# A change to a kernel

A Trainium2 kernel in raw Bass. Each change is traced through the code before it is run; then its result is given, and at the end why.

## The inputs

From the reference program:

~~~python
D_MODEL = 1024
BATCH = 1
SEQ = 512
DEPTH = 1
DEC_BATCH = 8
DEC_SEQ = 4
PAST_LEN = 2048
PAGE_SIZE = 128
HEAD_DIM = 64
D_ATT = D_MODEL
N_ATT_HEADS = D_ATT // HEAD_DIM
D_SSM = D_MODEL
N_SSM_HEADS = D_SSM // HEAD_DIM
N_SSM_GROUPS = 2
D_STATE = 128
CONV_WIDTH = 4
CONV_DIM = D_SSM + 2 * N_SSM_GROUPS * D_STATE
SSD_CHUNK = 128
D_MIX = D_ATT + D_SSM
DILATED_CONFIGS = ((128, 1), (512, 4), (2048, 16))
MAX_WINDOW = 2048
ATT_BLOCK = 128
PEER_HEADS = 8
PEER_NKEYS = 128
PEER_EXPERTS = PEER_NKEYS * PEER_NKEYS
PEER_TOPK = 16
PEER_DKEY = 256
PEER_BLOCK = 128
LN_EPS = 1e-5
RMS_EPS = 1e-5
ALPHA = (2 * DEPTH) ** 0.25
BETA = (8 * DEPTH) ** -0.25
Q_OFF = 0
K_OFF = D_ATT
V_OFF = 2 * D_ATT
Z_OFF = 3 * D_ATT
XBC_OFF = Z_OFF + D_SSM
DT_OFF = XBC_OFF + CONV_DIM
N_IN = DT_OFF + N_SSM_HEADS
kernel_name = 'hybrid_ssd_dilated_peer_step'
~~~

The reference program's inputs, by name, type and shape:

~~~text
x_prompt: float32 [1, 512, 1024]
x_sample: float32 [8, 4, 1024]
cache_k: float32 [1, 8, 2048, 16, 64]
cache_v: float32 [1, 8, 2048, 16, 64]
state_conv: float32 [1, 8, 3, 1536]
state_ssm: float32 [1, 8, 16, 64, 128]
w_in: float32 [1, 1024, 5648]
conv_w: float32 [1, 1536, 4]
conv_b: float32 [1, 1536]
dt_bias: float32 [1, 16]
a_log: float32 [1, 16]
d_skip: float32 [1, 16]
ssm_norm_g: float32 [1, 1024]
w_out: float32 [1, 2048, 1024]
ln1_g: float32 [1, 1024]
ln1_b: float32 [1, 1024]
peer_wq: float32 [1, 1024, 2048]
peer_keys: float32 [1, 2, 128, 128]
peer_u: float32 [1, 16384, 1024]
peer_v: float32 [1, 16384, 1024]
ln2_g: float32 [1, 1024]
ln2_b: float32 [1, 1024]
~~~

## The kernel

This version passes the check below. Parts that the changes do not touch are left out, as marked.

~~~python
import math
from contextlib import ExitStack
import numpy as np
import concourse.bass as bass
from concourse import mybir
F32 = mybir.dt.float32
U32 = mybir.dt.uint32
F32R = mybir.dt.float32r
I32 = mybir.dt.int32
ALU = mybir.AluOpType
ACT = mybir.ActivationFunctionType
AX = mybir.AxisListType
P = 128
D = 1024
DC = D // P
SEQ, NB, NT = 512, 8, 4
NS = NB * NT
TOK = SEQ + NS
HALF = TOK // 2
QT = SEQ // P
TILES = QT + 1
# ... lines 22 to 32 left out
PH, PK, TOPK = 8, 128, 16
# ... lines 34 to 38 left out
GRP = 4
def rows(i):
    return P if i < QT else NS
# ... lines 42 to 53 left out
def constants():
# ... lines 55 to 74 left out
    at, parts = {}, []
    n = 0
    for name, a in cols.items():
        at[name] = (n, a.shape[1])
# ... lines 79 to 81 left out
CONST_AT, CONST_TABLE, PROMPT_BIAS, SAMPLE_BIAS = constants()
# ... lines 83 to 85 left out
        self.sem, self.base, self.n = sem, 0, 0
# ... lines 87 to 98 left out
def layer(nc, t):
    ctx = ExitStack()
    with ctx:
        def sem(name):
            return ctx.enter_context(nc.semaphore(name))
        KW = 256
        overlays = []
        def overlay(at, *dims, kind=F32):
            n = len(overlays)
            with nc.sbuf_tensor(f"under{n}", [P, int(at * KW)], F32):
                with nc.sbuf_tensor(f"overlay{n}", [P, int(np.prod(dims))], kind) as tensor:
                    overlays.append((tensor, dims))
            return shaped(tensor[:, :], dims)
# ... lines 112 to 119 left out
        def cut(at, *dims):
            n = int(np.prod(dims))
            assert at * KW + n <= 206 * KW, (at, dims)
            return shaped(arena[:, int(at * KW):int(at * KW) + n], dims)
        def product(pe, out, lhs, rhs, start, stop):
            pe.matmul(out, lhs[0], rhs[0], start=start, stop=False)
            pe.matmul(out, lhs[0], rhs[1], start=False, stop=False)
            return pe.matmul(out, lhs[1], rhs[0], start=False, stop=stop)
        consts = cut(0, CONST_W)
        def const(name):
            at, w = CONST_AT[name]
# ... lines 131 to 171 left out
        bank = ctx.enter_context(nc.psum_tensor("bank", [P, 8, 512], F32))
# ... lines 173 to 196 left out
        def copy_cache(sp, side, x):
# ... lines 198 to 200 left out
            sp.dma_start(cutout(t[dst], 0), cutout(t[src], NT * D)).then_inc(copied, 16)
# ... lines 202 to 220 left out
        def act_project(act):
            for c in range(DC):
                act.wait_ge(x_in[c // 4], 16)
                act.copy(xs[0][:, c, 0:TOK], xraw[:, c]).then_inc(x_hi, 1)
            act.wait_ge(dtw_in, 32)
            act.copy(dtw[0], dtw_raw).then_inc(x_hi, 1)
            def hi(x, s, free):
                act.wait_ge(w_raw[s], x * 16 + 16)
                act.wait_ge(*free)
                act.copy(ws[0][:, s], wraw[:, s]).then_inc(w_hi, 1)
# ... lines 231 to 242 left out
        def pool_project(pool):
            pool.sem_inc(w_lo, 4)
            pool.memset(nothing, 0.0).then_inc(x_pad, 1)
            pool.wait_ge(x_pad, 1)
            for k in range(2):
                pool.tensor_copy(xs[k][:, :, TOK:], nothing.unsqueeze(1).to_broadcast([P, DC, TPAD - TOK])).then_inc(x_pad, 1)
            pool.memset(xbc[:, :, 0:3], 0.0).then_inc(zeroed, 1)
            pool.memset(dt, 0.0).then_inc(zeroed, 1)
            with pool.Fori(0, BLOCKS // 4) as x:
                for s in range(4):
                    pool.wait_ge(w_hi, x * 4 + (s + 1))
                    pool.tensor_tensor(ws[1][:, s], wraw[:, s], ws[0][:, s].bitcast(F32), ALU.subtract).then_inc(w_lo, 1)
        def dve_split_x(dve):
            for c in range(DC):
                dve.wait_ge(x_hi, c + 1)
                dve.tensor_tensor(xs[1][:, c, 0:TOK], xraw[:, c], xs[0][:, c, 0:TOK].bitcast(F32), ALU.subtract).then_inc(x_lo, 1)
            dve.wait_ge(x_hi, DC + 1)
            dve.tensor_tensor(dtw[1], dtw_raw, dtw[0].bitcast(F32), ALU.subtract).then_inc(x_lo, 1)
        def pe_project(pe):
            pe.sem_inc(feat_ready, 4)
# ... lines 263 to 290 left out
        def dve_project(dve):
            def keep(j, s, dst):
                dve.wait_ge(feat_ready, j + 5)
                dve.tensor_copy(dst.rearrange("p o (h n) -> p (o h) n", h=2),
                                bank[:, 2 * (s % 2):2 * (s % 2) + 2, 0:HALF]).then_inc(feat_kept, 1)
# ... lines 296 to 308 left out
            with dve.Fori(0, VG // 2) as x:
                for n in range(2 * TILES):
                    s, i = n // TILES, n % TILES
                    dve.wait_ge(rows_ready, x * 10 + (n + 1))
                    dve.tensor_copy(vz[0:rows(i), i, bass.ds(x * 512 + s * 256, 256)], bank[0:rows(i), 4 + n % 2, 0:2 * P]).then_inc(rows_kept, 1)
        after = {}
# ... lines 315 to 373 left out
        def silu(act, f):
# ... lines 375 to 377 left out
            act.activation(xc[:, bass.ds(f, 1)].rearrange("p o n -> p (o n)"), ctmp[:, n], ACT.Silu).then_inc(silu_done, 1)
        silu_slot = [0]
        def sp_states(sp):
# ... lines 381 to 387 left out
            sp.dma_start(t["o_vs"], vz[0:NS, QT, 0:D]).then_inc(vs_stored, 16)
# ... lines 389 to 404 left out
        def pool_stage(pool):
            pool.wait_ge(rows_ready, VG * TILES)
            def pair(p, s):
                for dst, lo in ((qst, 0), (kst, 8)):
                    pool.tensor_copy(dst[:, s], qk[:, bass.ds(p + lo, 1), 0:SEQ].rearrange("p o n -> p (o n)")).then_inc(staged, 1)
# ... lines 410 to 416 left out
        def pe_attend(pe):
            pe.sem_inc(turned, 2)
            pe.sem_inc(pv_done, 2)
# ... lines 420 to 442 left out
            with pe.Fori(0, H // 4) as pp:
                us = list(units(pp))
# ... lines 445 to 459 left out
        def dve_attend(dve):
            dve.sem_inc(s_free, 2)
            dve.sem_inc(att_kept, 2)
# ... lines 463 to 479 left out
            with dve.Fori(0, H // 4) as pp:
                dve_chain.enter(pp, 16)
                us = list(units(pp))
# ... lines 483 to 488 left out
        def act_attend(act):
            act.sem_inc(exp_done, 2)
            act.sem_inc(pt_kept, 2)
# ... lines 492 to 497 left out
            def keep(n, s, r, i, u):
# ... lines 499 to 501 left out
                act.copy(ptst[:, n % 2, 0:k], bank[:, 2 + n % 2, 0:k]).then_inc(pt_kept, 1)
            with act.Fori(0, H // 4) as pp:
                us = list(units(pp))
# ... lines 505 to 509 left out
            for n in range(2 * QT):
                i, c0 = n // 2, 4 * (n % 2)
                act.wait_ge(attT_ready, n + 1)
                act.copy(mixT[:, c0:c0 + 4, i * P:(i + 1) * P], bank[:, 6 + n % 2, :].rearrange("p (c n) -> p c n", c=4)).then_inc(attT_kept, 1)
# ... lines 514 to 525 left out
        TW = HR + 4 * NT
# ... lines 527 to 549 left out
        def dve_samples(dve):
            dve.wait_ge(zeroed, 4)
            dve.wait_ge(sbias_in, 16)
            dve.sem_inc(d_biased, 1)
            dve.sem_inc(d_out, 3)
            dve.sem_inc(d_rows, 1)
            def place_q(s, b):
                dve.wait_ge(k_used, b * DC + DC)
                for r in range(2):
                    dst = qflat[s].rearrange("p (c w) -> p c w", w=72)
                    dve.tensor_copy(dst[E * r:E * r + E, :, NT * r:NT * r + NT],
                                    qk[E * r:E * r + E, 0:DC, bass.ds(b * NT + SEQ, NT)]).then_inc(qd_ready, 1)
# ... lines 562 to 604 left out
        def act_samples(act):
            act.sem_inc(d_exp, 1)
            act.sem_inc(d_kept, 1)
# ... lines 608 to 611 left out
            def keep(b):
# ... lines 613 to 615 left out
                act.copy(ptnew[0:NT], bank[0:NT, 5, 0:ROWS]).then_inc(d_kept, 1)
            act.wait_ge(ks_turned, 1)
            act.copy(ksam[0:NS].rearrange("p (b n) -> p b n", b=2), bank[0:NS, 6:8, :]).then_inc(ks_kept, 1)
            def values_of(b0, first):
                for n, (lo, hi, dst) in enumerate(((0, 3, vring[:, 0:3]), (3, 6, vring[:, 3:6]), (6, 7, vring2))):
                    if not first:
                        act.wait_ge(v_used, b0 * KB + (hi - KB))
                    act.dma_start(dst, t["cache_v"][bass.ds(b0, 1), lo:hi].rearrange("b k p n -> p (b k) n")).then_inc(v_in[n], 16)
                if not first:
                    act.wait_ge(d_pv, b0 + 1)
                act.dma_start(vnew[0:NT], t["o_vs"][bass.ds(b0 * NT, NT)]).then_inc(vnew_in, 16)
# ... lines 627 to 638 left out
        def pe_samples(pe):
            pe.sem_inc(k_used, 2 * DC)
            pe.sem_inc(d_turned, 1)
            pe.sem_inc(d_pv, 1)
            pe.sem_inc(d_back, 1)
# ... lines 644 to 672 left out
            def turn_out(b):
                pe.wait_ge(d_rows, b + 2)
                pe.wait_ge(d_out, b * 2 + 3)
                for c in range(DC):
                    lo = c * TW - 2 * NT * (c % 4)
# ... lines 678 to 870 left out
        def act_ssd_run(act):
            act.wait_ge(d_out, 3 + 2 * NB)
            for i in range(TILES):
# ... lines 874 to 883 left out
                act_ssd.count_done(i, "b_kept", act.copy(btok[0:r], bank[0:r, 2, 0:GR * N].rearrange("p (g n) -> p g n", n=N)))
# ... lines 885 to 891 left out
                act_ssd.count_done(i, "cb_kept", act.copy(cbs[0:r, :, 0:r], bank[0:r, 2, 0:GR * r].rearrange("p (g n) -> p g n", n=r)))
# ... lines 893 to 903 left out
                act_ssd.count_done(i, "zsilu", act.activation(zs[0:r], vz[0:r, i, D:2 * D], ACT.Silu))
# ... lines 905 to 916 left out
        def dve_ssd_run(dve):
            dve.wait_ge(normg_in, 16)
            dve.wait_ge(consts_in, 96)
            for i in range(TILES):
                r = rows(i)
# ... lines 922 to 927 left out
                dve_ssd.count_done(i, "wdiff", dve.tensor_tensor(wsum[0:r], bank[0:r, 3, H:2 * H], tmpa[0:r, 0], ALU.subtract))
# ... lines 929 to 988 left out
                for g in range(GR):
                    c = slice(g * 512, (g + 1) * 512)
                    dve_ssd.count_done(i, f"n{g}", dve.scalar_tensor_tensor(yo[0:r, c], yb[0:r, c], rstd[0:r, g:g + 1], normg[0:r, c], ALU.mult, ALU.mult))
        def sp_dump5(sp):
# ... lines 993 to 1005 stand in the diff
            x, residual = hpre[0:r, s], loaded()
            step(dve.scalar_tensor_tensor(x.rearrange("p (b n) -> p b n", b=2), residual.rearrange("p (b n) -> p b n", b=2), ALPHA,
                                          product, ALU.mult, ALU.add))
            lnm["sum", n] = step.base + step.n
# ... lines 1010 to 1020 left out
            step(dve.tensor_scalar(x, x, mv[0:r, s, 0:1], mv[0:r, s, 1:2], ALU.subtract, ALU.mult))
# ... lines 1022 to 1024 left out
            step(dve.tensor_tensor(dst, x, b[0:r], ALU.add))
            lnm["out", n] = step.base + step.n
        def act_root(act, n, i):
            act.wait_ge(ln_step.sem, lnm["var", n])
            act.activation(mv[0:rows(i), n % 2, 1:2], mv[0:rows(i), n % 2, 1:2], ACT.Sqrt).then_inc(ln_root, 1)
# ... lines 1030 to 1036 stand in the diff
                if i >= 2:
                    sp.wait_ge(ln_step.sem, lnm["sum", i - 2])
# ... lines 1039 to 1051 stand in the diff
                if i:
                    turn_h(pe, i - 1)
            turn_h(pe, QT)
# ... lines 1055 to 1066 stand in the diff
            for i in range(TILES):
                def loaded(i=i):
                    dve.wait_ge(xres_in[i % 2], 16 * (i // 2 + 1))
# ... lines 1070 to 1112 stand in the diff
                pe.wait_ge(s_kept, f * 2 + 2)
                for i in range(TILES):
                    mm = pe.matmul(bank[0:rows(i), 4 + 2 * (s % 2) + i // QT, (i % QT) * P:(i % QT + 1) * P],
                                   qT[:, s % 2, i * P:i * P + rows(i)], skT[:, s % 2], start=True, stop=True)
                mm.then_inc(s_ready, 1)
            with pe.Fori(0, QF // 4) as k:
                for s in range(5):
                    if s < 4:
                        query(k * 4 + s, s)
                    if s:
# ... lines 1123 to 1134 stand in the diff
            with dve.Fori(0, QF // 4) as k:
                for s in range(4):
                    f = k * 4 + s
                    dve.wait_ge(s_ready, f + 3)
                    dve.tensor_copy(sall[:, 0:QT, bass.ds(f, 1)].rearrange("p i o n -> p i (o n)"),
# ... lines 1140 to 1161 stand in the diff
            NEGBIG = -3.0e38
            fences = []
            with dve.Fori(0, TILES) as i:
                step.enter(i, PER_TILE)
                step(dve.tensor_copy(sc, sall[:, bass.ds(i, 1)].rearrange("p o f n -> p (o f) n")))
# ... lines 1167 to 1183 left out
                top16(lambda f: sc[:, f], PK, lambda f, k: sv[:, f, K8 * k:K8 * k + K8], lambda f, k: su[:, f, K8 * k:K8 * k + K8], QF)
                step.wait(dve)
                step(dve.tensor_copy(si, su))
                v = sv.rearrange("p (h s) k -> p h s k", s=2)
                step(dve.tensor_tensor(cand, v[:, :, 0].unsqueeze(3).to_broadcast([P, PH, TOPK, TOPK]),
                                       v[:, :, 1].unsqueeze(2).to_broadcast([P, PH, TOPK, TOPK]), ALU.add))
                step.wait(dve)
                flat = cand.rearrange("p h a b -> p h (a b)")
                top16(lambda f: flat[:, f], TOPK * TOPK, lambda f, k: cv[:, f, K8 * k:K8 * k + K8],
                      lambda f, k: cu[:, f, K8 * k:K8 * k + K8], PH)
                step.wait(dve)
                step(dve.tensor_scalar(ca, cu, 4, None, ALU.logical_shift_right))
                step(dve.tensor_scalar(cb_, cu, 15, None, ALU.bitwise_and))
                step.wait(dve)
                step(dve.tensor_copy(caf[:, 0], ca))
                step(dve.tensor_copy(caf[:, 1], cb_))
                step(dve.tensor_tensor(cv2, cv, cv[:, :, 0:1].to_broadcast([P, PH, TOPK]), ALU.subtract))
# ... lines 1201 to 1203 left out
                iv = si.rearrange("p (h s) k -> p h s k", s=2)
                for side in range(2):
                    step(dve.tensor_tensor(hot, caf[:, side].unsqueeze(3).to_broadcast([P, PH, TOPK, TOPK]),
                                           const("iota")[:, 0:TOPK].unsqueeze(1).unsqueeze(1).to_broadcast([P, PH, TOPK, TOPK]), ALU.is_equal))
                    step.wait(dve)
                    step(dve.tensor_tensor(hot, hot, iv[:, :, side].unsqueeze(2).to_broadcast([P, PH, TOPK, TOPK]), ALU.mult))
                    step.wait(dve)
                    step(dve.tensor_reduce(chosen[:, side].rearrange("p (h k) -> p h k", k=TOPK), hot, AX.X, ALU.add))
                    step.wait(dve)
                dve.wait_ge(gate_exp, i + 1)
                step(dve.tensor_reduce(hsum, cv2, AX.X, ALU.add))
                step.wait(dve)
                step(dve.reciprocal(hrec, hsum))
                step.wait(dve)
                step(dve.tensor_tensor(chosen[:, 2].rearrange("p (h k) -> p h k", k=TOPK), cv2,
                                       hrec.unsqueeze(2).to_broadcast([P, PH, TOPK]), ALU.mult))
                step.wait(dve)
            step.leave(TILES)
        AHEAD = 12
# ... lines 1223 to 1235 stand in the diff
        GROUPS = PK // GRP
        def sp_up(sp):
            for s in range(4):
# ... lines 1239 to 1255 stand in the diff
                    keep(x * 4 + s, s, x)
            def keep_slab(n, s):
                sp.wait_ge(g_kept, n * GS + (GS + 2))
                sp.dma_start(t["gate"][bass.ds(n, 1)].rearrange("s p a n -> p (s a) n"), slab[s]).then_inc(slab_stored[s], 16)
            def last_rows(n, more=True):
                for s in range(4):
                    if more:
                        fetch(n * 4 + (EARLY + s + 4), s)
# ... lines 1264 to 1266 left out
            with sp.Fori(0, (SLABS - 3) // 2) as x:
                for s in range(2):
                    keep_slab(x * 2 + s, s)
                    last_rows(x * 2 + (s + 1))
            for n in range(SLABS - 3, SLABS):
                keep_slab(n, n % 2)
# ... lines 1273 to 1300 stand in the diff
                act.wait_ge(ch_turned, i + 2)
                act.copy(slotT[:, :, bass.ds(i * P, P)], bank[:, 6, 0:3 * P].rearrange("p (j n) -> p j n", j=3)).then_inc(ch_kept, 1)
            def last_rows(n, sl, more=True):
                for s in range(4):
# ... lines 1305 to 1311 stand in the diff
                                 bank[:, 4 + par, :].rearrange("p (n a) -> p n a", a=P)).then_inc(g_kept, 1)
            with act.Fori(0, (SLABS - 1) // 2) as x:
                for sl in range(2):
                    act.wait_ge(slab_stored[sl], x * 16 + 16)
# ... lines 1316 to 1339 stand in the diff
                        mm = product(pe, bank[:, 2 * (s % 2) + half, 0:HALF], [w[:, s, c] for w in us],
                                     [h[:, c, half * HALF:(half + 1) * HALF] for h in hh], c == 0, c == DC - 1)
                mm.then_inc(u_done, 1)
            with pe.Fori(0, TILES) as i:
                for n in range(AHEAD):
# ... lines 1345 to 1347 left out
                for j in range(3):
                    mm = pe.transpose(bank[:, 6, j * P:(j + 1) * P], chosen[:, j], ident)
                mm.then_inc(ch_turned, 1)
            pe.wait_ge(ch_kept, TILES + 1)
            with pe.Fori(0, SLABS) as n:
                for s in range(4):
                    up(n * 4 + (EARLY + s), s)
                    for par in range(2):
# ... lines 1356 to 1358 left out
                        for j in range(4):
                            mm = pe.matmul(bank[:, 4 + par, j * P:(j + 1) * P], hot_b[:, par, j], hot_a[:, par, j], start=True, stop=True)
                        mm.then_inc(g_done, 1)
        def dve_onehots(dve):
            dve.sem_inc(weighted, 8)
            dve.wait_ge(ch_kept, TILES + 1)
            with dve.Fori(0, TOK // 8) as x:
                for par in range(2):
                    w = x * 2 + par
                    dve.wait_ge(g_done, w + 1)
                    for j in range(4):
                        at = lambda row: slotT[:, row, bass.ds(w * 4 + j, 1)]
                        dve.tensor_scalar(hot_a[:, par, j], const("iota"), at(0), None, ALU.is_equal)
                        last = dve.tensor_scalar(hot_b[:, par, j], const("iota"), at(1), at(2), ALU.is_equal, ALU.mult)
# ... lines 1373 to 1382 stand in the diff
            sem(n) for n in ("v_hi", "v_lo", "ga_hi", "ga_lo", "weighted", "vp_done", "added", "acc_zeroed"))
        def sp_rows(sp, x, par, k):
            a = x * 8 + (par * GRP + k)
            sp.wait_ge(v_lo, a + 1)
            sp.dma_start(vraw[:, k], t["peer_v"][bass.ds(a, 1)].rearrange("a p n -> p (a n)")).then_inc(vraw_in[k], 16)
        def sp_gelus(sp, x, par):
            g = x * 2 + par
            sp.wait_ge(weighted, g * GRP + 4)
            sp.dma_start(agrp[par], t["act"][bass.ds(g, 1)].rearrange("g p k n -> p (g k) n")).then_inc(a_in[par], 16)
        def sp_gates(sp, x, par):
            g = x * 2 + par
            sp.dma_start(ggrp[par].rearrange("p (s a n) -> p s (a n)", a=GRP, n=SLAB),
                         t["gate"].rearrange("s p a n -> p s (a n)")[:, :, bass.ds(g * (GRP * SLAB), GRP * SLAB)])\
                .then_inc(gate_in[par], 16)
        def sp_first_group(sp):
            sp.wait_ge(ch_kept, TILES + 1)
            for s in range(4):
                sp.wait_ge(a_stored[s], 32)
            sp_gelus(sp, 0, 0)
            for k in range(GRP):
                sp_rows(sp, 0, 0, k)
# ... lines 1404 to 1412 stand in the diff
                for k in range(GRP):
                    sp_rows(sp, x, par, k)
            group(0, 1)
            with sp.Fori(1, GROUPS // 2) as x:
# ... lines 1417 to 1419 left out
        def pool_values_lo(pool):
            pool.wait_ge(u_done, PK)
            with pool.Fori(0, PK // 8) as x:
                for j in range(8):
# ... lines 1424 to 1429 stand in the diff
                    if k == 0:
                        act.wait_ge(vp_done, x * (2 * DC) + (par * DC + DC))
                    act.wait_ge(vraw_in[k], x * 32 + (16 * par + 16))
                    act.copy(vs[0][:, j], vraw[:, k]).then_inc(v_hi, 1)
                    act.wait_ge(weighted, x * 8 + (j + 9))
                    act.copy(ga[0][:, j], prod[:, j % 2]).then_inc(ga_hi, 1)
        def pe_values(pe):
            pe.sem_inc(vp_done, 2 * DC)
            pe.wait_ge(gelu_done, PK + 2)
            pe.wait_ge(g_kept, SLABS * GS + 2)
            with pe.Fori(0, GROUPS // 2) as x:
                for par in range(2):
                    g = x * 2 + par
                    pe.wait_ge(ga_lo, g * GRP + (GRP + 2))
                    pe.wait_ge(v_lo, g * GRP + (GRP + 4))
                    for c in range(DC):
                        pe.wait_ge(added, g * DC + (c + 5))
                        for half in range(2):
                            for k in range(GRP):
                                j = par * GRP + k
                                mm = product(pe, bank[:, 2 * (c % 4) + half, 0:HALF], [v[:, j, c * P:(c + 1) * P] for v in vs],
                                             [w[:, j, half * HALF:(half + 1) * HALF] for w in ga], k == 0, k == GRP - 1)
                        mm.then_inc(vp_done, 1)
        def dve_values(dve):
            dve.sem_inc(added, 8)
            dve.sem_inc(ga_lo, 2)
            dve.wait_ge(slab_stored[0], 16 * (2 + SLABS // 2))
            dve.wait_ge(slab_stored[1], 16 * (1 + SLABS // 2))
            dve.wait_ge(u_done, PK)
            dve.memset(acc, 0.0).then_inc(acc_zeroed, 1)
            dve.wait_ge(acc_zeroed, 1)
            def weigh(g2, par, g):
                def times(k):
# ... lines 1463 to 1465 left out
                    dve.wait_ge(ga_lo, g * GRP + (k + 1))
                    dve.tensor_tensor(prod[:, k % 2].rearrange("p (s n) -> p s n", n=SLAB),
                                      agrp[par][:, k].rearrange("p (s n) -> p s n", n=SLAB),
                                      ggrp[par].rearrange("p (s a n) -> p s a n", a=GRP, n=SLAB)[:, :, k], ALU.mult).then_inc(weighted, 1)
                def low(k):
                    dve.wait_ge(ga_hi, g * GRP + (k + 1))
                    j = par * GRP + k
                    dve.tensor_tensor(ga[1][:, j], prod[:, k % 2], ga[0][:, j].bitcast(F32), ALU.subtract).then_inc(ga_lo, 1)
                times(0)
                for k in range(1, GRP):
                    times(k)
                    low(k - 1)
                low(GRP - 1)
            def add(g2, par, g):
                for c in range(DC):
# ... lines 1481 to 1483 left out
                    dve.tensor_tensor(v, v, bank[:, 2 * (c % 4):2 * (c % 4) + 2, 0:HALF], ALU.add).then_inc(added, 1)
            weigh(0, 0, 0)
            with dve.Fori(0, GROUPS // 2 - 1) as x:
# ... lines 1487 to 1490 left out
            x = GROUPS // 2 - 1
# ... lines 1492 to 1495 left out
        def sp_final(sp):
            sp.wait_ge(vp_done, (GROUPS + 2) * DC)
            sp.dma_start(lng, t["ln2_g"]).then_inc(ln2_in, 16)
            sp.dma_start(lnb, t["ln2_b"]).then_inc(ln2_in, 16)
            for i in range(TILES):
                sp.wait_ge(ln_step.sem, lnm["out", TILES + i])
                s = (TILES + i) % 2
                sp.dma_start(t["o_y"][i * P:i * P + rows(i)], xres[0:rows(i), s]).then_inc(y_stored[s], 16)
            sp.wait_ge(y_stored[1], 48)
            sp.wait_ge(y_stored[0], 32)
        def pe_final(pe):
            pe.wait_ge(added, GROUPS * DC + 8)
            for i in range(TILES):
                if i >= 2:
                    pe.wait_ge(ln_step.sem, lnm["sum", TILES + i - 2])
                for c in range(DC):
                    mm = pe.transpose(bank[0:rows(i), 2 * (i % 2) + c // 4, (c % 4) * P:(c % 4 + 1) * P], acc[:, c, i * P:i * P + rows(i)], ident)
                mm.then_inc(o_turned, 1)
        def dve_final(dve):
            dve.wait_ge(ln2_in, 32)
            for i in range(TILES):
                def loaded(i=i):
# ... lines 1518 to 1520 left out
                    return h1[0:rows(i), i]
                layer_norm(dve, TILES + i, i, xres[0:rows(i), (TILES + i) % 2], lng, lnb, bank[0:rows(i), 2 * (i % 2):2 * (i % 2) + 2, :], loaded)
# ... lines 1523 to 1526 left out
        def _(dve):
            dve.sem_inc(feat_kept, 2)
            dve.sem_inc(rows_kept, 2)
# ... lines 1530 to 1541 left out
        def _(act):
            act.sem_inc(silu_done, 1)
# ... lines 1544 to 1552 left out
            act_final(act)
        @block.gpsimd
        def _(pool):
            pool_project(pool)
            pool_stage(pool)
# ... lines 1558 to 1564 stand in the diff
            pe_project(pe)
            pe_attend(pe)
            pe_samples(pe)
            pe_ssd_run(pe)
            pe_out(pe)
# ... lines 1570 to 1587 left out
def lay_out(a):
    f = {k: np.asarray(v) for k, v in a.items()}
    tok = np.concatenate([f["x_prompt"].reshape(SEQ, D), f["x_sample"].reshape(NS, D)], 0)
    w = f["w_in"][0]
    blocks = lambda m: m.reshape(DC, P, m.shape[1] // P, P).transpose(2, 1, 0, 3)
    qkv_z = np.concatenate([w[:, 4 * D:4 * D + XF * P], w[:, 0:2 * D], w[:, 2 * D:4 * D]], 1)
    across = lambda v: np.broadcast_to(v[None, :], (P, v.shape[0]))
    perseq = lambda m, n: m.transpose(2, 0, 1).reshape(n, P, -1).transpose(1, 0, 2)
    ins = {
        "consts": CONST_TABLE,
        "x": tok,
        "xT": tok.T.reshape(DC, P, TOK).transpose(1, 0, 2),
# ... lines 1600 to 1607 left out
        "cache_v": f["cache_v"][0][:, sample_positions()].reshape(NB, KB, P, D),
        "ssm_norm_g": across(f["ssm_norm_g"][0]),
        "state_ssm": f["state_ssm"][0].transpose(0, 3, 1, 2).reshape(NB, N, D),
        "w_out": f["w_out"][0].reshape(16, P, D).transpose(1, 0, 2),
        "ln1_g": across(f["ln1_g"][0]), "ln1_b": across(f["ln1_b"][0]),
        "peer_wq": blocks(f["peer_wq"][0]), "peer_keys": f["peer_keys"][0].transpose(2, 0, 1),
        "peer_u": f["peer_u"][0].reshape(PK, PK, DC, P).transpose(0, 3, 2, 1),
        "peer_v": f["peer_v"][0].reshape(PK, PK, D),
        "ln2_g": across(f["ln2_g"][0]), "ln2_b": across(f["ln2_b"][0]),
        "cache_k": f["cache_k"][0].reshape(NB, WIN, D), "cache_vall": f["cache_v"][0].reshape(NB, WIN, D),
    }
    return {k: np.ascontiguousarray(v) for k, v in ins.items()}
OUTS = {
    "o_kT": (P, 8, TOK), "o_conv": (P, XF, 3), "o_ext": (P, XF, NB * 7), "o_v": (SEQ, D), "o_vs": (NS, D),
    "o_hp": (N, D), "o_hs": (NB, N, D),
    "o_ks": (NB, WIN, D), "o_vsall": (NB, WIN, D), "o_y": (TOK, D),
}
def kernel(**inputs):
# ... lines 1626 to 1629 left out
    t = {k: nc.dram_tensor(k, v.shape, F32, kind="ExternalInput").ap() for k, v in ins.items()}
    t.update({k: nc.dram_tensor(k, s, F32, kind="ExternalOutput").ap() for k, s in OUTS.items()})
    t["gate"] = nc.dram_tensor("gate", (TOK // SLAB, P, PK, SLAB), F32, kind="Internal").ap()
    t["act"] = nc.dram_tensor("act", (PK // GRP, P, GRP, TOK), F32, kind="Internal").ap()
    layer(nc, t)
    r = run(nc, [ins], core_ids=[0]).results[0]
    kT = r["o_kT"].transpose(2, 1, 0).reshape(TOK, H, E)
# ... lines 1637 to 1644 left out
    return (y[:SEQ].reshape(1, SEQ, D), y[SEQ:].reshape(NB, NT, D), k_prompt, v_prompt, conv_prompt, h_prompt,
            r["o_ks"].reshape(1, NB, WIN, H, E), r["o_vsall"].reshape(1, NB, WIN, H, E), conv_sample, h_sample)
~~~

## The check

Each version is built for the chip and then run in the instruction-level simulator with its race detector on. The run must end, and the outputs must be finite and agree with the reference within bounds. A version can fail by a data race, a semaphore race, a deadlock, NaN or inf, wrong values, a read of memory that it has not written, or a refusal by the build. The simulator fills memory that was never written with NaN and refuses most reads of bytes that still belong to an earlier tile.

## Change 1, to the kernel above

~~~diff
--- before.py
+++ after.py
@@ -993,13 +993,14 @@
             for s in range(2):
                 sp.wait_ge(hn_stored[s], 16 * (NB // 2))
         wout = cut(10, 16, D)
-        h1, h1T = cut(186, TILES, D), overlay(169, DC, TOK)
+        h1 = cut(186, TILES, D)
+        hh = overlay(169, DC, TOK, kind=F32R), overlay(142, DC, TOK, kind=F32R)
         xres, lng, lnb, hpre = cut(118, 2, D), cut(126, D), cut(130, D), cut(134, 2, D)
         bst6, mv = small(784, 2, 12), small(808, 2, 2)
         LN = 8
-        wout_in, ln_in, xres_in = sem("wout_in"), sem("ln_in"), [sem(f"xres_in{s}") for s in range(2)]
+        wout_in, ln_in, xres_in = [sem(f"wout_in{g}") for g in range(4)], sem("ln_in"), [sem(f"xres_in{s}") for s in range(2)]
         mixed, ln_step, ln_root = sem("mixed"), Steps(sem("ln_step")), sem("ln_root")
-        h_turned, h_keptT = sem("h_turned"), sem("h_keptT")
+        h_turned, h_hi, h_lo = sem("h_turned"), sem("h_hi"), sem("h_lo")
         lnm = {}
         def layer_norm(dve, n, i, dst, g, b, product, loaded):
             r, s, step = rows(i), n % 2, ln_step
@@ -1030,7 +1031,7 @@
         def sp_out(sp):
             act_ssd.wait(sp, QT, "last_kept")
             for g in range(4):
-                sp.dma_start(wout[:, 4 * g:4 * g + 4], t["w_out"][:, 4 * g:4 * g + 4]).then_inc(wout_in, 16)
+                sp.dma_start(wout[:, 4 * g:4 * g + 4], t["w_out"][:, 4 * g:4 * g + 4]).then_inc(wout_in[g], 16)
             sp.dma_start(lng, t["ln1_g"]).then_inc(ln_in, 16)
             sp.dma_start(lnb, t["ln1_b"]).then_inc(ln_in, 16)
             for i in range(TILES):
@@ -1039,13 +1040,14 @@
                 sp.dma_start(xres[0:rows(i), i % 2], t["x"][i * P:i * P + rows(i)]).then_inc(xres_in[i % 2], 16)
                 copy_cache(sp, 1, 7 + i)
         def pe_out(pe):
-            pe.wait_ge(wout_in, 64)
             act_ssd.wait(pe, QT, "last_kept")
             for i in range(TILES):
                 if i >= 2:
                     pe.wait_ge(ln_step.sem, lnm["sum", i - 2])
                 for half in range(2):
                     for c in range(16):
+                        if i == 0 and half == 0 and c % 4 == 0:
+                            pe.wait_ge(wout_in[c // 4], 16)
                         mm = pe.matmul(bank[0:rows(i), 2 * (i % 2) + half, :], mixT[:, c, i * P:i * P + rows(i)],
                                        wout[:, c, half * 512:(half + 1) * 512], start=(c == 0), stop=(c == 15))
                 mm.then_inc(mixed, 1)
@@ -1055,12 +1057,19 @@
         def turn_h(pe, i):
             pe.wait_ge(ln_step.sem, lnm["out", i])
             if i:
-                pe.wait_ge(h_keptT, 2 * i)
+                pe.wait_ge(h_lo, 2 * i)
             for c in range(DC):
                 mm = pe.transpose(bank[:, 4 + c // 4, (c % 4) * P:(c % 4) * P + rows(i)], h1[0:rows(i), i, c * P:(c + 1) * P],
                                   ident[0:rows(i), 0:rows(i)])
                 if c % 4 == 3:
                     mm.then_inc(h_turned, 1)
+        def turned_h(i, k):
+            return bank[:, 4 + k, :].rearrange("p (c n) -> p c n", n=P)[:, :, 0:rows(i)]
+        def low_h(dve, i):
+            for k in range(2):
+                dve.wait_ge(h_hi, 2 * i + k + 1)
+                hi, lo = (x[:, 4 * k:4 * k + 4, i * P:i * P + rows(i)] for x in hh)
+                dve.tensor_tensor(lo, turned_h(i, k), hi.bitcast(F32), ALU.subtract).then_inc(h_lo, 1)
         def dve_out(dve):
             dve.wait_ge(ln_in, 32)
             act_ssd.wait(dve, QT, "last_kept")
@@ -1070,43 +1079,57 @@
                     dve.wait_ge(mixed, i + 1)
                     return xres[0:rows(i), i % 2]
                 layer_norm(dve, i, i, h1[0:rows(i), i], lng, lnb, bank[0:rows(i), 2 * (i % 2):2 * (i % 2) + 2, :], loaded)
+                if i:
+                    low_h(dve, i - 1)
+            low_h(dve, QT)
         def act_out(act):
             for i in range(TILES):
                 act_root(act, i, i)
                 for k in range(2):
                     act.wait_ge(h_turned, 2 * i + k + 1)
-                    act.copy(h1T[:, 4 * k:4 * k + 4, i * P:i * P + rows(i)],
-                             bank[:, 4 + k, :].rearrange("p (c n) -> p c n", n=P)[:, :, 0:rows(i)]).then_inc(h_keptT, 1)
+                    act.copy(hh[0][:, 4 * k:4 * k + 4, i * P:i * P + rows(i)], turned_h(i, k)).then_inc(h_hi, 1)
         QF = 2 * PH
-        wq, qT, skT = cut(142, 4, DC, P), cut(158, 2, TOK), cut(74, 2, P)
+        qT, skT = cut(66, 2, TOK), cut(74, 2, P)
+        uraw = [overlay(at, DC, P) for at in (75, 79, 159, 163)]
+        us = overlay(84, 4, DC, P, kind=F32R), overlay(50, 4, DC, P, kind=F32R)
+        u_in, u_hi, u_lo = [sem(f"u_in{s}") for s in range(4)], sem("u_hi"), sem("u_lo")
         sall = cut(10, TILES, QF, PK)
-        wq_in, skT_in = [sem(f"wq_in{s}") for s in range(4)], sem("skT_in")
+        skT_in = sem("skT_in")
         q_ready, q_kept, s_ready, s_kept = (sem(n) for n in ("q_ready", "q_kept", "s_ready", "s_kept"))
         sall_zeroed = sem("sall_zeroed")
         def sp_query(sp):
             sp.dma_start(skT, t["peer_keys"]).then_inc(skT_in, 16)
             for s in range(4):
-                sp.dma_start(wq[:, s], t["peer_wq"][s]).then_inc(wq_in[s], 16)
+                sp.dma_start(uraw[s], t["peer_wq"][s]).then_inc(u_in[s], 16)
+            for s in range(4):
                 copy_cache(sp, 1, 12 + s)
             with sp.Fori(1, QF // 4) as k:
                 for s in range(4):
-                    sp.wait_ge(q_ready, k * 4 + (s - 3))
-                    sp.dma_start(wq[:, s], t["peer_wq"][bass.ds(k * 4 + s, 1)].rearrange("f p c n -> p (f c) n")).then_inc(wq_in[s], 16)
+                    sp.wait_ge(u_lo, k * 4 + (s - 3))
+                    sp.dma_start(uraw[s], t["peer_wq"][bass.ds(k * 4 + s, 1)].rearrange("f p c n -> p (f c) n")).then_inc(u_in[s], 16)
+        def hi_of(act, s, q):
+            act.wait_ge(u_in[s], q * 16 + 16)
+            act.copy(us[0][:, s], uraw[s]).then_inc(u_hi, 1)
         def pool_query(pool):
+            pool.sem_inc(v_lo, 4)
             pool.wait_ge(mixed, TILES)
             pool.memset(sall[:, QT], 0.0).then_inc(sall_zeroed, 1)
+            with pool.Fori(0, (QF + PK) // 4) as x:
+                for s in range(4):
+                    pool.wait_ge(u_hi, x * 4 + (s + 1))
+                    pool.tensor_tensor(us[1][:, s], uraw[s], us[0][:, s].bitcast(F32), ALU.subtract).then_inc(u_lo, 1)
         def pe_query(pe):
-            pe.wait_ge(h_keptT, 2 * TILES)
+            pe.wait_ge(h_lo, 2 * TILES)
             pe.wait_ge(skT_in, 16)
             pe.wait_ge(ln_step.sem, lnm["out", QT])
             pe.sem_inc(s_ready, 2)
             def query(f, s):
-                pe.wait_ge(wq_in[s], (f - s) * 4 + 16)
+                pe.wait_ge(u_lo, f + 1)
                 pe.wait_ge(q_kept, f + 1)
                 for half in range(2):
                     for c in range(DC):
-                        mm = pe.matmul(bank[:, 2 * (s % 2) + half, 0:HALF], wq[:, s, c], h1T[:, c, half * HALF:(half + 1) * HALF],
-                                       start=(c == 0), stop=(c == DC - 1))
+                        mm = product(pe, bank[:, 2 * (s % 2) + half, 0:HALF], [w[:, s, c] for w in us],
+                                     [h[:, c, half * HALF:(half + 1) * HALF] for h in hh], c == 0, c == DC - 1)
                 mm.then_inc(q_ready, 1)
             def score(f, s):
                 pe.wait_ge(q_kept, f + 3)
@@ -1123,12 +1146,16 @@
                         score(k * 4 + (s - 1), s - 1)
         def act_query(act):
             act.sem_inc(q_kept, 2)
+            act.wait_ge(mixed, TILES)
+            for s in range(4):
+                hi_of(act, s, 0)
             with act.Fori(0, QF // 4) as k:
                 for s in range(4):
                     f = k * 4 + s
                     act.wait_ge(q_ready, f + 1)
                     act.wait_ge(s_ready, f + 1)
                     act.copy(qT[:, s % 2].rearrange("p (h n) -> p h n", h=2), bank[:, 2 * (s % 2):2 * (s % 2) + 2, 0:HALF]).then_inc(q_kept, 1)
+                    hi_of(act, s, k + 1)
         def dve_query(dve):
             dve.sem_inc(s_kept, 4)
             dve.wait_ge(sall_zeroed, 1)
@@ -1140,22 +1167,22 @@
                                     bank[:, 4 + 2 * (s % 2), :].rearrange("p (i n) -> p i n", n=P)).then_inc(s_kept, 1)
                     dve.tensor_copy(sall[0:NS, QT, bass.ds(f, 1)].rearrange("p o n -> p (o n)"), bank[0:NS, 5 + 2 * (s % 2), 0:P]).then_inc(s_kept, 1)
         K8 = 8
-        sc, sv = cut(75, QF, PK), cut(83, QF, TOPK)
-        su = cut(84, QF, TOPK).bitcast(U32)
-        si = cut(85, QF, TOPK)
-        cand = cut(86, PH, TOPK, TOPK)
-        cv, cu, ca = cut(94, PH, TOPK), cut(94.5, PH, TOPK).bitcast(U32), cut(95, PH, TOPK).bitcast(U32)
-        caf = cut(95.5, 2, PH, TOPK)
-        cb_ = cut(96.5, PH, TOPK).bitcast(U32)
-        hot = cut(97, PH, TOPK, TOPK)
-        chosen = cut(105, 3, PH * TOPK)
-        hsum, hrec = cut(106.5, PH), cut(106.6, PH)
-        slotT = cut(161.5, 3, TILES * P)
+        sc, sv = cut(100, QF, PK), cut(108, QF, TOPK)
+        su = cut(109, QF, TOPK).bitcast(U32)
+        si = cut(110, QF, TOPK)
+        cand = cut(111, PH, TOPK, TOPK)
+        cv, cu, ca = cut(119, PH, TOPK), cut(119.5, PH, TOPK).bitcast(U32), cut(120, PH, TOPK).bitcast(U32)
+        caf = cut(120.5, 2, PH, TOPK)
+        cb_ = cut(121.5, PH, TOPK).bitcast(U32)
+        hot = cut(122, PH, TOPK, TOPK)
+        chosen = cut(130, 3, PH * TOPK)
+        hsum, hrec = cut(131.5, PH), cut(131.6, PH)
+        slotT = cut(133, 3, TILES * P)
         TOP = 12 * QF // 2
         picked, gate_exp, ch_turned, ch_kept = sem("picked"), sem("gate_exp"), sem("ch_turned"), sem("ch_kept")
         topk = Steps(sem("topk"))
         PER_TILE = 1 + 5 * QF + 2 + 5 * PH + 5 + 2 * 3 + 3
-        cv2 = cut(107, PH, TOPK)
+        cv2 = cut(132, PH, TOPK)
         def dve_topk(dve):
             step = topk
             dve.wait_ge(s_kept, 2 * QF + 4)
@@ -1223,13 +1250,10 @@
         EARLY, SLABS = AHEAD * TILES, TOK // SLAB
         assert EARLY + SLABS * GRP == PK
         slab = [cut(10, PK, SLAB), cut(26, PK, SLAB)]
-        hh = overlay(108, DC, TOK, kind=F32R), overlay(125, DC, TOK, kind=F32R)
-        uraw, us = overlay(142, 4, DC, P), (overlay(50, 4, DC, P, kind=F32R), overlay(169, 4, DC, P, kind=F32R))
         aring = cut(66, 4, TOK)
-        hot_a, hot_b = cut(75, 2, 4, P), cut(79, 2, 4, P)
-        h_hi, h_lo = sem("h_hi"), sem("h_lo")
-        u_in, a_stored = [sem(f"u_in{s}") for s in range(4)], [sem(f"a_stored{s}") for s in range(4)]
-        u_hi, u_lo, u_done, gelu_done = (sem(n) for n in ("u_hi", "u_lo", "u_done", "gelu_done"))
+        hot_a, hot_b = cut(100, 2, 4, P), cut(104, 2, 4, P)
+        a_stored = [sem(f"a_stored{s}") for s in range(4)]
+        u_done, gelu_done = sem("u_done"), sem("gelu_done")
         hot_ready, g_done, g_kept = (sem(n) for n in ("hot_ready", "g_done", "g_kept"))
         slab_stored = [sem(f"slab_stored{s}") for s in range(2)]
         GS = SLAB // 4
@@ -1239,17 +1263,14 @@
                 sp.sem_inc(a_stored[s], 16)
             for s in range(2):
                 sp.sem_inc(slab_stored[s], 16)
-            def fetch(a, s, first=False):
-                if first:
-                    sp.wait_ge(q_ready, QF)
-                else:
-                    sp.wait_ge(u_lo, a - 3)
-                sp.dma_start(uraw[:, s], t["peer_u"][bass.ds(a, 1)].rearrange("a p c n -> p (a c) n")).then_inc(u_in[s], 16)
+            def fetch(a, s):
+                sp.wait_ge(u_lo, a + (QF - 3))
+                sp.dma_start(uraw[s], t["peer_u"][bass.ds(a, 1)].rearrange("a p c n -> p (a c) n")).then_inc(u_in[s], 16)
             def keep(a, s, g):
                 sp.wait_ge(gelu_done, a + 3)
                 sp.dma_start(t["act"][bass.ds(g, 1), :, s].rearrange("g p n -> p (g n)"), aring[:, s]).then_inc(a_stored[s], 16)
             for s in range(4):
-                fetch(s, s, True)
+                fetch(s, s)
             with sp.Fori(0, EARLY // 4) as x:
                 for s in range(4):
                     fetch(x * 4 + (s + 4), s)
@@ -1273,28 +1294,20 @@
                 if n < SLABS - 1:
                     last_rows(n + 1, n + 1 < SLABS - 1)
         def act_up(act):
-            act.wait_ge(h_keptT, 2 * TILES)
             act.wait_ge(s_ready, QF + 2)
-            for c in range(DC):
-                act.copy(hh[0][:, c], h1T[:, c]).then_inc(h_hi, 1)
             act.sem_inc(ch_kept, 1)
             act.sem_inc(gelu_done, 2)
             act.sem_inc(g_kept, 2)
-            def hi(a, s, q):
-                act.wait_ge(u_in[s], q * 16 + 16)
-                act.copy(us[0][:, s], uraw[:, s]).then_inc(u_hi, 1)
             def gelu(a, s, q):
                 act.wait_ge(u_done, a + 1)
                 act.wait_ge(a_stored[s], q * 16 + 16)
                 act.activation(aring[:, s].rearrange("p (h n) -> p h n", h=2), bank[:, 2 * (s % 2):2 * (s % 2) + 2, 0:HALF],
                                ACT.Gelu).then_inc(gelu_done, 1)
-            for s in range(4):
-                hi(s, s, 0)
             with act.Fori(0, TILES) as i:
                 for n in range(AHEAD):
                     a, q = i * AHEAD + n, i * (AHEAD // 4) + n // 4
                     gelu(a, n % 4, q)
-                    hi(a + 4, n % 4, q + 1)
+                    hi_of(act, n % 4, q + (QF // 4 + 1))
                     if n == AHEAD - 3:
                         act.wait_ge(topk.sem, i * PER_TILE + after["shifted"])
                         act.activation(cv2, cv2, ACT.Exp).then_inc(gate_exp, 1)
@@ -1305,7 +1318,7 @@
                     a, q = n * 4 + (EARLY + s), n + EARLY // 4
                     gelu(a, s, q)
                     if more:
-                        hi(a + 4, s, q + 1)
+                        hi_of(act, s, q + (QF // 4 + 1))
                     for par in range(2):
                         act.wait_ge(g_done, n * GS + (2 * s + par + 3))
                         act.copy(slab[sl][:, :, 8 * s + 4 * par:8 * s + 4 * par + 4].rearrange("p a n -> p n a"),
@@ -1316,24 +1329,13 @@
                     last_rows(x * 2 + sl, sl)
             act.wait_ge(slab_stored[(SLABS - 1) % 2], 16 * (SLABS // 2 + 1))
             last_rows(SLABS - 1, (SLABS - 1) % 2, False)
-        def pool_up(pool):
-            pool.sem_inc(v_lo, 4)
-            for c in range(DC):
-                pool.wait_ge(h_hi, c + 1)
-                pool.tensor_tensor(hh[1][:, c], h1T[:, c], hh[0][:, c].bitcast(F32), ALU.subtract).then_inc(h_lo, 1)
-            pool.wait_ge(h_lo, DC)
-            with pool.Fori(0, PK // 4) as x:
-                for s in range(4):
-                    pool.wait_ge(u_hi, x * 4 + (s + 1))
-                    pool.tensor_tensor(us[1][:, s], uraw[:, s], us[0][:, s].bitcast(F32), ALU.subtract).then_inc(u_lo, 1)
         def pe_up(pe):
             pe.sem_inc(ch_turned, 1)
             pe.sem_inc(g_done, 2)
             pe.wait_ge(q_kept, QF + 2)
             pe.wait_ge(s_kept, 2 * QF + 4)
-            pe.wait_ge(h_lo, DC)
             def up(a, s):
-                pe.wait_ge(u_lo, a + 1)
+                pe.wait_ge(u_lo, a + (QF + 1))
                 pe.wait_ge(gelu_done, a + 1)
                 for half in range(2):
                     for c in range(DC):
@@ -1373,10 +1375,10 @@
                     last.then_inc(hot_ready, 1)
         acc = cut(10, DC, TOK)
         ga = overlay(27, 8, TOK, kind=F32R), overlay(44, 8, TOK, kind=F32R)
-        agrp = [cut(at, GRP, TOK) for at in (99, 61)]
-        ggrp = [cut(at, GRP * TOK) for at in (107.5, 69.5)]
-        vraw, vs = overlay(83, 4, D), (overlay(116, 8, D, kind=F32R), overlay(148, 8, D, kind=F32R))
-        prod = overlay(180, 2, TOK)
+        agrp = [cut(at, GRP, TOK) for at in (124, 93)]
+        ggrp = [cut(at, GRP * TOK) for at in (164.5, 173)]
+        vraw, vs = overlay(108, 4, D), (overlay(61, 8, D, kind=F32R), overlay(132.5, 8, D, kind=F32R))
+        prod = overlay(181.5, 2, TOK)
         a_in, gate_in = [sem(f"a_in{s}") for s in range(2)], [sem(f"gate_in{s}") for s in range(2)]
         vraw_in = [sem(f"vraw_in{s}") for s in range(4)]
         v_hi, v_lo, ga_hi, ga_lo, weighted, vp_done, added, acc_zeroed = (
@@ -1404,9 +1406,9 @@
         def sp_values(sp):
             for s in range(2):
                 sp.wait_ge(slab_stored[s], 16 * (1 + (SLABS + 1 - s) // 2))
-            sp_gates(sp, 0, 0)
             for s in range(4):
                 sp.wait_ge(a_stored[s], 16 * (GROUPS + 1))
+            sp_gates(sp, 0, 0)
             def group(x, par):
                 sp_gelus(sp, x, par)
                 sp_gates(sp, x, par)
@@ -1424,6 +1426,8 @@
                     pool.wait_ge(v_hi, x * 8 + (j + 1))
                     pool.tensor_tensor(vs[1][:, j], vraw[:, j % GRP], vs[0][:, j].bitcast(F32), ALU.subtract).then_inc(v_lo, 1)
         def act_values(act):
+            for s in range(4):
+                act.wait_ge(a_stored[s], 16 * (GROUPS + 1))
             with act.Fori(0, GROUPS // 2) as x:
                 for j in range(8):
                     par, k = j // GRP, j % GRP
@@ -1558,7 +1562,6 @@
             pool_qdiag0(pool)
             pool_ssd_run(pool)
             pool_query(pool)
-            pool_up(pool)
             pool_values_lo(pool)
         @block.tensor
         def _(pe):
~~~

### Trace

1. Hunks in order.
   - `wout_in` becomes four semaphores. `h1T` becomes the pair `hh` at 169 and 142. `h_keptT` becomes `h_hi`/`h_lo`.
   - `pe_out` waits per group of `wout`.
   - `turn_h` waits on `h_lo`. `turned_h` and `low_h` read banks 4 and 5 from DVE. `act_out` writes `hh[0]`.
   - Query phase: `qT` moves to 66, `uraw` becomes four overlays (75, 79, 159, 163), `us` sits at 84 and 50, and `wq_in` merges into `u_in`. The pool lo loop now runs 36 trips. Query products use three passes.
   - Top-k buffers move to 100..140.5, and `hot_a`/`hot_b` to 100 and 104.
   - `fetch` and `up` counts shift by QF, and `hi_of` counts by `QF // 4`. `pool_up` disappears.
   - Value buffers move, `sp_gates(sp, 0, 0)` goes later, and `act_values` gains `a_stored` waits.

2. Weight loads. PE at i=0, half=0 waits `wout_in[c // 4]` at c=0, 4, 8, 12, each for 16. Half 1 and later tiles follow on the same queue with all four waits already passed. Each semaphore has one DMA, so no mixed count arises.

3. Could the new `low_h` close a cycle? For tile i, PE runs matmul i, then `turn_h(i-1)`, which waits `h_lo` ≥ 2(i-1).
   - i=1: `turn_h(0)` needs only out 0. ACT copies tile 0 and reaches `act_root(1)`, layer norm 1 ends, then `low_h(0)` raises `h_lo` to 2.
   - i=2: matmul 2 is issued before `turn_h(1)`, whose `h_lo` ≥ 2 comes from `low_h(0)`, placed before layer norm 2 on DVE. ACT then reaches `act_root(2)`.
   - Last: layer norm 4 ends, `low_h(3)` gives 8, `turn_h(QT)` proceeds, and `low_h(QT)` gives 10, which `pe_query` awaits.
   No cycle.

4. Do DVE and ACT collide in PSUM, which the Trainium skill's PSUM page says raises an error per bank × quadrant? DVE reads bank 4+k only after `h_hi` ≥ 2i+k+1, so ACT's copy of that bank has finished. ACT may then be in bank 5 while DVE is in bank 4: different banks. PE rewrites bank 4 for tile i after `h_lo` ≥ 2i, which covers both reads of tile i-1. The new `tensor_tensor` has one PSUM input and one SBUF input with equal shapes [P,4,r], which is legal. The elements that it reads are those the transposes wrote, since the slice ends at `rows(i)`.

5. Query placement in KiB per partition. `sall` is 10..50 (40), `us[1]` 50..66, `qT` 66..70.25, `skT` 74..75, `uraw` 75..83 and 159..167, `us[0]` 84..100, `hh[1]` 142..159, `hh[0]` 169..186, `h1` 186..206. All are disjoint. `wout` covers 10..74: pool waits `mixed` ≥ 5 before `sall` and `us[1]`, and `qT` is written after `q_ready`. `us[0]` also follows `mixed` ≥ 5.

6. Is `uraw` at 75..83 or 159..167 still in use when `sp_query` loads it? SP has passed `last_kept` and lnm sum 2, but not `mixed` for tiles 3 and 4, so a `mixT` there would race. The `mixT` placement is left out. The printed buffers of that phase (`wout` to 74, `xres` from 118) leave room for its 34 KiB at 84..118, which would put 75..83 outside. Nothing printed puts a live reader in either place.

7. Counts for `u_in`, `u_hi` and `u_lo`. Query item f uses slot f%4.
   - `hi_of(s, 0)` waits 16. In the loop, k=0 waits 32 for item 4, whose DMA waited `u_lo` ≥ 1.
   - k=3 waits 80, the fifth load of the slot, which is `fetch(s, s)` with `u_lo` ≥ 13+s. Items 12..15 had their hi copies in trip k=2, so this is reachable.
   - `up(0)` waits `u_lo` ≥ 17, which is item 16. After `gelu(0)`, q+5 = 5 gives 96, the load of a=4, whose fetch waits `u_lo` ≥ 17.
   - Total hi copies: 4 + 16 + 60 + 64 = 144, and pool runs (16+128)/4 = 36 trips of 4 = 144.
   All agree.

8. Is `us[0]` overwritten while PE or pool reads it? ACT overwrites slot s after `q_ready` ≥ f+1, or after `u_done` ≥ a+1 in `gelu`. That product itself followed `u_lo`, so pool had finished. Pool overwrites `us[1]` after that hi. The reader is closed on both sides.

9. `aring` is 66..74.5, now over `qT` as well as `skT`. ACT first writes it after `s_ready` ≥ 18 (2 initial + 16 scores), so every score read has completed.

10. Top-k layout: `sc` 100..108, `sv`/`su`/`si` to 111, `cand` 111..119, `cv` to `cb_` 119..122, `hot` 122..130, `chosen` 130..131.5, `hsum` from float 33664 and `hrec` at 33689..33697, `cv2` 132..132.5, `slotT` 133..140.5. No overlap, and none touches `us[0]` or `hh[1]`. Old owners `mixT`, `xres`, `lng`, `lnb` and `hpre` were last read before `s_kept` completed.

11. Value phase: `ga` 27..61, `vs[0]` 61..93, `agrp[1]` 93..101.5, `vraw` 108..124, `agrp[0]` 124..132.5, `vs[1]` 132.5..164.5, `ggrp` 164.5..181.5, `prod` 181.5..185.75. Disjoint, and below `h1`.

12. Early loads there. `sp_first_group` fills `agrp[0]` and `vraw` after `ch_kept` ≥ 6, when ACT has evacuated the last transpose of `chosen`; `hot`, `cv2` and the candidates precede it. It touches neither `hot_a` (100..108) nor `slotT`.
    `ggrp[0]` overlaps `uraw[3]` and `hh[0]`. SP now first waits `a_stored` ≥ 528 = 16 + 32·16, which requires gelu 127 and hence `u_done` 128.
    `vs[0]` overlaps `aring`, still read by stores after gelu. The new ACT waits for 528 on all four cover that.

13. `vs[1]` overlaps `slotT`, `hh[1]` and `uraw`. Pool waits `u_done` ≥ 128, which alone does not cover the last one-hot reads of `slotT`. It also waits `v_hi`, though, and ACT reaches that only after every `g_done`, so DVE's one-hots have been consumed. `prod` over `hh[0]` follows DVE's `u_done` wait.

14. Final phase: `lng`/`lnb` at 126..134 overlap `agrp[0]` and `vs[1]`. SP waits `vp_done` = 34·8 = 272 = 16 + 256, so all products are finished. `v_lo` still gets its 4 in `pool_query`, before any later use.

15. Weighing: counts, bank order and reuse all close. The riskiest new access is the fill of `uraw` at 75 before `mixed` completes; the printed spacing leaves room for `mixT` above it. Next is `vs[0]` over `aring`, closed by `act.wait_ge(a_stored[s], 16 * (GROUPS + 1))`. Three-pass products drop only low·low, so values should hold. The forecast is a pass.

Verdict before the run: it passes the check (chance of passing: 86 in 100).

### Result

The version passed the check.

## Why change 1 passed

A near version failed with a semaphore race:

~~~text
SemaphoreRace: PE (I-5705) waits for semaphore $170 wout_in >= 16, which can be met by SP (I-7870) (incremented it to 16) and also by SP (I-7873) (incremented it to 64): on hardware the wait may pass after either.
~~~

From that version to this one:

~~~diff
--- before.py
+++ after.py
@@ -999,5 +999,5 @@
         bst6, mv = small(784, 2, 12), small(808, 2, 2)
         LN = 8
-        wout_in, ln_in, xres_in = sem("wout_in"), sem("ln_in"), [sem(f"xres_in{s}") for s in range(2)]
+        wout_in, ln_in, xres_in = [sem(f"wout_in{g}") for g in range(4)], sem("ln_in"), [sem(f"xres_in{s}") for s in range(2)]
         mixed, ln_step, ln_root = sem("mixed"), Steps(sem("ln_step")), sem("ln_root")
         h_turned, h_hi, h_lo = sem("h_turned"), sem("h_hi"), sem("h_lo")
@@ -1032,5 +1032,5 @@
             act_ssd.wait(sp, QT, "last_kept")
             for g in range(4):
-                sp.dma_start(wout[:, 4 * g:4 * g + 4], t["w_out"][:, 4 * g:4 * g + 4]).then_inc(wout_in, 16)
+                sp.dma_start(wout[:, 4 * g:4 * g + 4], t["w_out"][:, 4 * g:4 * g + 4]).then_inc(wout_in[g], 16)
             sp.dma_start(lng, t["ln1_g"]).then_inc(ln_in, 16)
             sp.dma_start(lnb, t["ln1_b"]).then_inc(ln_in, 16)
@@ -1048,5 +1048,5 @@
                     for c in range(16):
                         if i == 0 and half == 0 and c % 4 == 0:
-                            pe.wait_ge(wout_in, 4 * c + 16)
+                            pe.wait_ge(wout_in[c // 4], 16)
                         mm = pe.matmul(bank[0:rows(i), 2 * (i % 2) + half, :], mixT[:, c, i * P:i * P + rows(i)],
                                        wout[:, c, half * 512:(half + 1) * 512], start=(c == 0), stop=(c == 15))
~~~

The easiest place to break is the early start on `w_out`. PE no longer waits for all 64 before its first matmul; it waits at c = 0, 4, 8 and 12, while the four quarter loads may be in flight together.

`pe.wait_ge(wout_in[c // 4], 16)` is safe because `wout_in` is now four semaphores. `.then_inc(wout_in[g], 16)` gives each exactly one DMA, so 16 can only mean that this quarter has landed.

The near version kept one `wout_in` and waited `4 * c + 16`. At c = 0 that is 16. The message says SP's I-7870 (to 16) and I-7873 (to 64) can each meet it. Increments from four unordered loads make the partial value ambiguous. The rule comes from the message and from the Trainium skill's DMA page: engines finish independently, and DMAs in flight that share a semaphore can fill each other's count. The old kernel was protected by `pe.wait_ge(wout_in, 64)`, the full total.

The rest holds too. `low_h(dve, i - 1)` runs before the next layer norm, and `turn_h` waits `h_lo` at 2, 4, 6, 8, so banks 4 and 5 are rewritten only after DVE's reads. Hi copies (4 + 16 + 60 + 64 = 144) match Pool's 36 trips of 4. The simulator pass is no proof for the chip, which was not run.

The trace in hindsight. The forecast was right. Step 2 decided it: "Each semaphore has one DMA, so no mixed count arises" is what the near version violates. It did not say why a mixed count would be unsafe, and step 15 ranked other accesses as riskier.

A false item, step 12: "`hot_a` (100..108)". `hot_a` is 100..104 and `hot_b` 104..108; the conclusion stands.

Step 6 rested on a guess at `mixT`, whose placement is left out. Step 10's last reads of the layer-norm buffers rest partly on left-out lines. The pass settles, for the simulator, the early `uraw` fill and the `vs[0]` over `aring` reuse.

To carry over. When one wait for the total of several DMAs is split into waits for partial arrivals, check that each increment that a partial wait does not count is ordered after that wait or after the increments that it counts, or give each partial wait a semaphore that only its own DMA increments, because loads in flight together may finish in any order.
